# A change to a kernel

A Trainium2 kernel in raw Bass. Each change is traced through the code before it is run; then its result is given, and at the end why.

## The inputs

From the reference program:

~~~python
D_MODEL = 1024
BATCH = 1
SEQ = 256
DEPTH = 1
N_MEM = 256
DA_HEADS = 4
DA_HEAD_DIM = 64
DA_V_DIM = 2 * DA_HEAD_DIM
DA_WIDTH = DA_HEADS * 2 * DA_HEAD_DIM
ROPE_THETA = 10000.0
Q_BLOCK = 128
SSM_WIDTH = 512
SSM_GROUP = 16
SSM_GROUPS = SSM_WIDTH // SSM_GROUP
SSM_STATE = 64
X_HEADS = 4
X_HEAD_DIM = D_MODEL // X_HEADS
N_EXPERTS = 32
TOP_K = 4
D_FF = D_MODEL
SWIGLU_LIMIT = 7.0
SWIGLU_ALPHA = 1.702
MOE_BLOCK = 256
EPS = 1e-6
IN_WIDTH = 3 * DA_WIDTH + SSM_WIDTH + 2 * D_MODEL
IN_SPLITS = (DA_WIDTH, 2 * DA_WIDTH, 3 * DA_WIDTH, 3 * DA_WIDTH + SSM_WIDTH, 3 * DA_WIDTH + SSM_WIDTH + D_MODEL)
kernel_name = 'hybrid_diffattn_s5_moe_encoder_layer'
~~~

The reference program's inputs, by name, type and shape:

~~~text
x: float32 [1, 256, 1024]
mem: float32 [1, 256, 1024]
norm_mix_g: float32 [1, 1024]
w_in: float32 [1, 1024, 4096]
lambda_q1: float32 [1, 64]
lambda_k1: float32 [1, 64]
lambda_q2: float32 [1, 64]
lambda_k2: float32 [1, 64]
subln_g: float32 [1, 128]
ssm_a_re: float32 [1, 2, 32, 64]
ssm_a_im: float32 [1, 2, 32, 64]
ssm_log_dt: float32 [1, 2, 32]
ssm_b_re: float32 [1, 2, 32, 64, 16]
ssm_b_im: float32 [1, 2, 32, 64, 16]
ssm_c_re: float32 [1, 2, 32, 16, 64]
ssm_c_im: float32 [1, 2, 32, 16, 64]
ssm_d: float32 [1, 512]
w_glu: float32 [1, 512, 1024]
w_branch_attn: float32 [1, 512, 1024]
w_branch_ssm: float32 [1, 512, 1024]
w_mix_out: float32 [1, 1024, 1024]
norm_cross_g: float32 [1, 1024]
norm_mem_g: float32 [1, 1024]
w_xq: float32 [1, 1024, 1024]
w_xkv: float32 [1, 1024, 2048]
w_xo: float32 [1, 1024, 1024]
norm_ffn_g: float32 [1, 1024]
w_router: float32 [1, 1024, 32]
b_router: float32 [1, 32]
w_e1: float32 [1, 32, 1024, 2048]
b_e1: float32 [1, 32, 2048]
w_e2: float32 [1, 32, 1024, 1024]
b_e2: float32 [1, 32, 1024]
norm_final_g: float32 [1024]
~~~

## The kernel

This version passes the check below. Parts that the changes do not touch are left out, as marked.

~~~python
from contextlib import ExitStack
import concourse.bass as bass
from concourse import mybir
F32 = mybir.dt.float32
I32 = mybir.dt.int32
ALU = mybir.AluOpType
ACT = mybir.ActivationFunctionType
AX = mybir.AxisListType
P = 128
D = 1024
L = 256
KD = D // P
NT = L // P
HEADS = 4
DH = 64
WA = 512
G, NS, HG = 32, 64, 16
TC = 8
NC = L // TC
NE, TOPK = 32, 4
# ... lines 21 to 30 left out
STAGE = 4
C_ID = 0
C_UP = C_ID + P
C_ONE = C_UP + P
C_BLK = C_ONE + P
C_M16 = C_BLK + P
# ... lines 37 to 40 left out
C_END = C_TRI + NE
# ... lines 42 to 58 left out
def build(nc, T, out):
    ctx = ExitStack()
    with ctx:
        def sb(name, cols, parts=P, dt=F32):
            return ctx.enter_context(nc.sbuf_tensor(name, [parts, cols], dt))
        def sem(name):
            return ctx.enter_context(nc.semaphore(name))
        ring = sb("ring", 8 * 2048 + 8 * 1024)
        w1 = ring[:, 0:16384].rearrange("p (k n) -> p k n", k=KD)
        w2 = ring[:, 16384:24576].rearrange("p (k n) -> p k n", k=KD)
        s5w = ring[:, 0:8192].rearrange("p (c g t h) -> p c g t h", c=2, g=G, t=TC)
        s5b = ring[:, 8192:16384].rearrange("p (g c t h) -> p g c t h", g=G, c=2, t=TC)
        lin = ring[:, 8192:16384].rearrange("p (g c m) -> p g c m", g=G, c=2)
        toep = ring[:, 16384:20480].rearrange("p (g m) -> p g m", g=G)
        bsplit = ring[:, 20480:22528].rearrange("p (c g d h) -> p c g d h", c=2, g=G, d=2)
        zst = ring[:, 20480:22528].rearrange("p (k c g) -> p k c g", k=NC, c=2)
# ... lines 75 to 84 stand in the diff
        prep = ring[0:G, 8192:16384]
        stage = sb("stage", STAGE * 2048)
        slot = [stage[:, i * 2048:(i + 1) * 2048].rearrange("p (k n) -> p k n", k=4) for i in range(STAGE)]
        con = sb("con", C_END)
# ... lines 89 to 93 left out
        hnT = hnt[:, :].rearrange("p (k l) -> p k l", k=KD)
        a1 = sb("a1", 2048)
        a2 = sb("a2", 2048)
        t1, t2, t3 = sb("t1", 2048), sb("t2", 2048), sb("t3", 2048)
        gaT = a1[:, :].rearrange("p (k l) -> p k l", k=KD)
# ... lines 99 to 102 left out
        u4 = a2[:, 1024:2048].rearrange("p (t n) -> p t n", t=TC)
        u5 = a2[:, 0:1024].rearrange("p (a t h) -> p a t h", a=8, t=TC)
        qn = t1[:, 0:1024].rearrange("p (t n) -> p t n", t=NT)
# ... lines 106 to 120 stand in the diff
        ct = ct_[:, :].rearrange("p (c j n) -> p c j n", c=2, j=4)
        wi_ = sb("wi_", 1024)
        wpow = wi_[:, 0:512].rearrange("p (c t g) -> p c t g", c=2, t=TC)
        ipow = wi_[:, 512:1024].rearrange("p (c t g) -> p c t g", c=2, t=TC)
# ... lines 125 to 130 stand in the diff
        lam8 = sb("lam8", 2 * 2 * 2 * G)
        sm = sb("sm", 3 * NT * 4 + 8)
        idx = sb("idx", NE + EXTRA + 2, dt=I32)
        pt = [ctx.enter_context(nc.psum_tensor(f"pt{i}", [P, 1024], F32)) for i in range(4)]
        PA, PB, PC, PD = range(4)
# ... lines 136 to 150 stand in the diff
        s_w1 = [sem(f"w1_chunk{k}_loaded") for k in range(KD)]
        s_w2 = [sem(f"w2_pair{k}_loaded") for k in range(KD // 2)]
        m_sel = sem("block_selected"); m_selw = sem("block_weighted"); m_x = sem("block_gathered")
        m_xn = sem("block_tokens_copied"); m_xt = sem("block_tokens_turned"); m_xT = sem("block_tokens_ready")
        m_w1u = sem("w1_chunks_consumed"); m_w2u = sem("w2_pairs_consumed"); m_st = sem("scatter_transposed")
        m_gs = sem("scatter_ready"); m_g2 = sem("gate_clamped"); m_sig = sem("gate_sigmoid"); m_act = sem("hidden_ready")
        m_at = sem("hidden_turned"); m_hT = sem("hidden_turned_ready"); m_y = sem("y_ready"); m_v = sem("block_dve_step")
        m_sc = sem("scattered")
        cols = {"u": ("w_in", 3 * WA), "q": ("w_in", 0), "k": ("w_in", WA), "v": ("w_in", 2 * WA)}
        SLABS = [(n, *cols[n], D) for n in "uqkv"]
        for n, w, c0, rows, count in (("ga", "w_in", 4 * WA, D, 2), ("gs", "w_in", 6 * WA, D, 2), ("mk", "w_xkv", 0, D, 2),
                                      ("mv", "w_xkv", D, D, 2), ("ba", "w_branch_attn", 0, WA, 2), ("gl", "w_glu", 0, WA, 2),
# ... lines 163 to 172 stand in the diff
            src = w1_dram[0, k] if e is None else w1_dram[bass.ds(e, 1), k].rearrange("a p n -> p (a n)")
            eng.dma_start(w1[:, k, :], src).then_inc(s_w1[k], 16)
        def load_w2(eng, e, kk):
            if e is None:
                src = w2_dram[0, :, 2 * kk:2 * kk + 2, :]
            else:
                src = w2_dram[bass.ds(e, 1), :, 2 * kk:2 * kk + 2, :].rearrange("a p k n -> p (a k) n")
            eng.dma_start(w2[:, 2 * kk:2 * kk + 2, :], src).then_inc(s_w2[kk], 16)
# ... lines 181 to 199 left out
        msk = part(6336, NT * NE).rearrange("p (t e) -> p t e", t=NT)
# ... lines 201 to 205 left out
        gT = stage[0:NE, 6656:6656 + L]
        wr = uT_[:, 0:KD * NE].rearrange("p (k e) -> p k e", k=KD)
        nbx = part(7168, 2)[0:NE]
# ... lines 209 to 215 stand in the diff
        gffn = wi_[:, :]
        be2 = t2[0:NE, 0:D]
        brt = t1[:, 1024:1024 + NE]
        @block.sync
# ... lines 220 to 234 stand in the diff
                load(sp, None, k)
            def refill(it, e):
                for k in range(KD):
                    sp.wait_ge(m_w1u, KD * (it - 1) + k + 1)
                    load_w1(sp, e, k)
                for kk in range(KD // 2):
                    sp.wait_ge(m_w2u, (KD // 2) * (it - 1) + kk + 1)
# ... lines 242 to 244 left out
            sp.wait_ge(S["ovi"], 1)
# ... lines 246 to 249 left out
            sp.wait_ge(S["gfin"], NT)
            sp.dma_start(out.rearrange("a (t p) n -> p (a t) n", p=P), h3).then_inc(s_out, 16)
            sp.wait_ge(s_out, 16)
        @block.gpsimd
        def _(pool):
            steps = [0]
            def link(ins):
# ... lines 257 to 265 stand in the diff
            pool.dma_start(are, T["ssm_a_re"].rearrange("a d g p -> g (a d) p")).then_inc(s_small, 16)
# ... lines 267 to 272 stand in the diff
                    src = T[n][0, d].rearrange("(j a) h p -> (a h) j p", j=4)
                    pool.dma_start(dst, src).then_inc(s_craw, 16)
            for c, n in enumerate(("ssm_b_re", "ssm_b_im")):
                for d in range(2):
                    pool.dma_start(braw[d * NS:(d + 1) * NS, c], T[n][0, d].rearrange("g p h -> p g h")).then_inc(s_braw, 16)
            for i, n in enumerate(("lambda_q1", "lambda_k1", "lambda_q2", "lambda_k2")):
                pool.dma_start(lamb[:, i * DH:(i + 1) * DH], T[n].broadcast_to([P, DH])).then_inc(s_lamb, 16)
            pool.dma_start(st[:, 32:33], T["subln_g"].rearrange("a p -> p a"), allow_slow_non_contiguous=True).then_inc(s_dskip, 16)
            pool.dma_start(st[:, 36:40], T["ssm_d"].rearrange("a (j p) -> p (a j)", p=P),
                           allow_slow_non_contiguous=True).then_inc(s_dskip, 16)
# ... lines 283 to 286 left out
            for t in range(TC):
# ... lines 288 to 292 left out
                link(pool.tensor_tensor(tmp_p, cr, li, ALU.mult))
                link(pool.tensor_tensor(s5w[:, 1, :, t, :], cn, lr, ALU.mult))
                last = pool.tensor_tensor(s5w[:, 1, :, t, :], s5w[:, 1, :, t, :], tmp_p, ALU.subtract)
# ... lines 296 to 311 stand in the diff
            pool.wait_ge(S["xop"], 2)
            pool.dma_start(brt, T["b_router"].broadcast_to([P, NE])).then_inc(s_rt, 16)
            link(pool.memset(t3[:, :], 0.0))
            pool.dma_start(t3[0:NE, :], T["b_e1"].rearrange("a e n -> (a e) n")).then_inc(s_b1, 16)
            pool.dma_start(be2, T["b_e2"].rearrange("a e n -> (a e) n")).then_inc(s_b1, 16)
            pool.dma_start(gfin, T["norm_final_g"].rearrange("(a n) -> a n", a=1).broadcast_to([P, D])).then_inc(s_gf, 16)
# ... lines 318 to 322 left out
        def _(pe):
            readers = [[], [], [], []]
            slots_used = [0]
            def take(u, *who):
                for name, n in readers[u]:
                    pe.wait_ge(S[name], n)
                readers[u] = list(who)
            def turn(dst, src):
                n = src.shape[0]
                return pe.transpose(dst, src, ident[0:n, 0:n])
            def weights(slab):
                got = []
                while slots_used[0] < len(SLOT_USES) and SLOT_USES[slots_used[0]][0] == SLAB_NO[slab]:
                    i = slots_used[0]
                    pe.wait_ge(s_slot[i % STAGE], 16 * (i // STAGE + 1))
# ... lines 338 to 340 left out
            def natural(slab, u, xT, *who):
                ws = weights(slab)
                take(u, *who)
                for t in range(NT):
# ... lines 345 to 351 stand in the diff
                for m in range(4):
# ... lines 353 to 359 stand in the diff
                    take(u, ("tokv", 2 * norm + i + 1))
                    for k in range(4):
                        for t in range(NT):
                            last = turn(pt[u][:, L * k + P * t:L * k + P * (t + 1)],
# ... lines 364 to 372 stand in the diff
                for t in range(TC):
                    turn(pt[PC][:, (c * TC + t) * G:(c * TC + t + 1) * G], pw[:, c, t, :])
            for c in range(2):
                last = turn(pt[PC][:, 512 + c * G:512 + (c + 1) * G], prep[:, 4096 + c * P:4096 + (c + 1) * P])
            last.then_inc(S["tabp"], 1)
            pe.wait_ge(s_craw, 64)
            take(PD, ("cta", 1))
            for c in range(2):
# ... lines 381 to 387 stand in the diff
            take(PC, ("uta", 1))
            for a in range(8):
                last = turn(pt[PC][:, P * a:P * (a + 1)], u5[:, a])
            last.then_inc(S["utp"], 1)
            flipped("ga0", PA, hnT, ("gates", 1))
            for n, src, u in ((1, qn, PD), (2, kn, PC)):
                pe.wait_ge(S["rope"], n)
# ... lines 395 to 398 left out
                last.then_inc(S["qkp"], 1)
            def scores(h):
                take(PD, ("smx", h + 1), ("pex", 4 * (h + 1)))
# ... lines 402 to 408 stand in the diff
                pe.wait_ge(S["pwv"], h + 1)
                take(PC, ("wta", h + 1))
# ... lines 411 to 434 left out
            values(1)
            turn_probs(2)
# ... lines 437 to 448 stand in the diff
            for r in range(8):
                u, read = ((PB, "lta"), (PD, "ltv"))[r % 2]
                take(u, (read, r // 2 + 1))
                for i in range(8):
# ... lines 453 to 522 stand in the diff
            flipped("xq0", PC, hnT, ("xqa", 1))
            flipped("xq1", PD, hnT, ("xqa", 2))
            pe.wait_ge(S["mka"], 2)
            for i, u in enumerate((PA, PB)):
                pe.wait_ge(S["xqa"], i + 1)
# ... lines 528 to 669 left out
        def _(act):
# ... lines 671 to 677 left out
            def copy(dst, src):
                return act.activation(dst, src, ACT.Copy)
            def unit(u, pat=None, **kw):
                return pt[u][:, :] if pat is None else pt[u][:, :].rearrange(pat, **kw)
# ... lines 682 to 707 left out
            act.wait_ge(s_u4, 8 * 16)
            copy(u5, u4.rearrange("p t (a h) -> p a t h", a=8)).then_inc(S["u4r"], 1)
            slab_done(act, "v")
            copy(vn, unit(PB, "p (t n) -> p t n", t=NT)).then_inc(S["vev"], 1)
            act.wait_ge(S["utp"], 1)
            copy(uT_[:, :], unit(PC)).then_inc(S["uta"], 1)
            slab_done(act, "ga0")
            act.wait_ge(S["tabp"], 1)
            copy(a1[:, 0:1024], unit(PA)).then_inc(S["gates"], 1)
# ... lines 717 to 723 stand in the diff
                    act.wait_ge(S["wtp"], h)
                for c in range(2):
                    for t in range(NT):
                        i = 2 * c + t
                        act.activation(prob[:, c, t], pt[PD][:, 512 * c + L * t:512 * c + L * (t + 1)], ACT.Exp,
                                       bias=sm[:, i:i + 1], scale=DH ** -0.5, accum_out=sm[:, 8 + i:9 + i]).then_inc(S["pex"], 1)
            def copy_probs(h):
                act.wait_ge(S["wtp"], h + 1)
                if h >= 2:
                    act.wait_ge(S["pvp"], h - 1)
                copy(wT[:, h % 2], pt[PC][:, 0:512].rearrange("p (k l) -> p k l", k=NT)).then_inc(S["wta"], 1)
            exps(0)
            slab_done(act, "ga1")
            copy(a1[:, 1024:2048], unit(PB)).then_inc(S["gates"], 1)
# ... lines 738 to 740 left out
            copy(a2[:, 0:1024], unit(PB)).then_inc(S["gates"], 1)
            copy_probs(1)
            exps(2)
            slab_done(act, "gs1")
# ... lines 745 to 769 stand in the diff
            for t in range(NT):
                square(mn[:, t], t2[:, t * D:(t + 1) * D], 4 + t)
            root(4, 6, NT, D, 2 * NT)
            act.activation(a1[:, :], a1[:, :], ACT.Sigmoid)
            act.activation(a2[:, :], a2[:, :], ACT.Sigmoid).then_inc(S["sgm"], 1)
# ... lines 775 to 794 stand in the diff
            act.wait_ge(S["mh"], 2)
            for t in range(NT):
                square(h3[:, t], hnT_flat[:, t * D:(t + 1) * D], 8 + t)
            root(8, 10, NT, D, 3 * NT)
            for i, u in enumerate((PC, PD)):
                slab_done(act, f"xq{i}")
                copy(a2[:, 1024 * i:1024 * (i + 1)], unit(u)).then_inc(S["xqa"], 1)
            for i, u in enumerate((PA, PB)):
                act.wait_ge(S["xmx"], i + 1)
# ... lines 804 to 850 left out
        def _(dve):
            steps = [0]
            def link(ins):
                steps[0] += 1
                ins.then_inc(s_v, 1)
                dve.wait_ge(s_v, steps[0])
            def bc(x, shape):
                return x.to_broadcast(shape)
            def normed(norm, src, dst):
# ... lines 860 to 862 left out
                for t in range(NT):
                    dve.tensor_scalar(dst[:, t], src[:, t], st[:, col + 2 + t:col + 3 + t], None, ALU.mult).then_inc(S["normed"], 1)
            def gained(norm, units, dst):
                for i, u in enumerate(units):
                    dve.wait_ge(S["tokp"], 2 * norm + i + 1)
                    g = gains[:, norm * KD + 4 * i:norm * KD + 4 * i + 4].unsqueeze(2).to_broadcast([P, 4, L])
                    dve.tensor_tensor(dst[:, 4 * i:4 * i + 4], pt[u][:, :].rearrange("p (k l) -> p k l", k=4), g,
# ... lines 870 to 876 stand in the diff
                last = dve.tensor_tensor_reduce(lamb[:, 2 * i * DH:(2 * i + 1) * DH], lamb[:, 2 * i * DH:(2 * i + 1) * DH],
                                                lamb[:, (2 * i + 1) * DH:(2 * i + 2) * DH], 1.0, 0.0, ALU.mult, ALU.add,
                                                st[:, 41 + i:42 + i])
            last.then_inc(S["lamx"], 1)
# ... lines 881 to 900 left out
            def powers(a, b, n):
# ... lines 902 to 904 left out
                zr, zi = pwn[:, 0, a:a + n], pwn[:, 1, a:a + n]
# ... lines 906 to 935 left out
            for n, slab, u, dst in ((1, "q", PB, qn), (2, "k", PA, kn)):
                slab_done(dve, slab)
                for t in range(NT):
# ... lines 939 to 945 left out
                    last = dve.tensor_tensor(y[:, :, 1], rt1[:, :, 1], rt2[:, :, 0], ALU.add)
                    if t < NT - 1:
# ... lines 948 to 953 stand in the diff
                dve.tensor_copy(ipow[NS:P, c, 1:8], wpow[NS:P, c, 7:0:-1])
                dve.memset(ipow[0:NS, c, 7], 1.0 - c)
# ... lines 956 to 970 left out
            for lo, hi, t in ((0, NS, TC - 1), (NS, P, 0)):
                dve.tensor_copy(l8[lo:hi, 0, 0], wpow[lo:hi, 0, t])
# ... lines 973 to 991 stand in the diff
            link(dve.tensor_scalar(st[:, 45:46], st[:, 45:46], LAMBDA_INIT, None, ALU.subtract))
            link(dve.tensor_scalar(st[:, 33:34], st[:, 32:33], 1.0 - LAMBDA_INIT, None, ALU.mult))
            def row_max(h):
                dve.wait_ge(S["scp"], h + 1)
                link(dve.tensor_reduce(sm[:, 4:8], pt[PD][:, :].rearrange("p (i l) -> p i l", i=4), AX.X, ALU.max))
                dve.tensor_scalar(sm[:, 0:4], sm[:, 4:8], -DH ** -0.5, None, ALU.mult).then_inc(S["smx"], 1)
            def weigh(h):
# ... lines 999 to 1002 left out
                    link(dve.tensor_scalar(prob[:, 1, t], prob[:, 1, t], sm[:, 20 + t:21 + t], None, ALU.mult))
                for t in range(NT):
# ... lines 1005 to 1019 stand in the diff
            dve.tensor_reduce(st[:, 20:28], t1[:, 0:1024].rearrange("p (i e) -> p i e", i=8), AX.X, ALU.add).then_inc(S["ssq"], 1)
            dve.wait_ge(S["root"], 2)
# ... lines 1022 to 1047 stand in the diff
                link(dve.tensor_tensor(prod, l8, xst[:, k - 1].unsqueeze(2).to_broadcast([P, 2, 2, G]), ALU.mult))
                link(dve.tensor_tensor(prod[:, 0], prod[:, 0], prod[:, 1], ALU.add))
                last = dve.tensor_tensor(xst[:, k], prod[:, 0], zst[:, k], ALU.add)
                if k < NC - 1:
                    link(last)
            last.then_inc(S["scan"], 1)
            dve.wait_ge(S["scan"], 1)
            dve.memset(enter[0:NS, :, :, 0:1], 0.0)
            dve.memset(enter[NS:P, :, :, NC - 1:NC], 0.0)
            for c in range(2):
                last = dve.tensor_copy(enter[NS:P, c, :, 0:NC - 1],
# ... lines 1059 to 1071 stand in the diff
                                  ALU.mult).then_inc(S["bsv"], 1)
                dve.wait_ge(S["bsv"], 2 * i + 1)
                dve.tensor_tensor(a1[:, 1024 * i:1024 * (i + 1)], a1[:, 1024 * i:1024 * (i + 1)],
                                  a2[:, 1024 * i:1024 * (i + 1)], ALU.add).then_inc(S["bsv"], 1)
            def residual(prefix, units, done):
                for i, u in enumerate(units):
                    slab_done(dve, f"{prefix}{i}")
# ... lines 1079 to 1085 stand in the diff
                dve.wait_ge(S["xsp"], i + 1)
                link(dve.tensor_reduce(sm[:, 24:28], pt[u][:, :].rearrange("p (i l) -> p i l", i=4), AX.X, ALU.max))
                dve.tensor_scalar(sm[:, 4 * i:4 * i + 4], sm[:, 24:28], -(D // HEADS) ** -0.5, None, ALU.mult).then_inc(S["xmx"], 1)
                dve.wait_ge(S["xmx"], i + 1)
            for i in range(2):
                dve.wait_ge(S["xex"], 4 * (i + 1))
# ... lines 1092 to 1108 left out
                dve.tensor_tensor(msk[:, t], lg[:, t], rep[:, t], ALU.not_equal).then_inc(S["msk"], 1)
# ... lines 1110 to 1196 left out
def kernel(**inputs):
# ... lines 1198 to 1202 left out
    arrays, T = {}, {}
    for name in _INS:
        a = _np.ascontiguousarray(inputs[name])
        arrays[f"in_{name}"] = a
        T[name] = nc.dram_tensor(f"in_{name}", a.shape, _mybir.dt.from_np(a.dtype), kind="ExternalInput").ap()
    arrays["consts"] = constants()
    T["consts"] = nc.dram_tensor("consts", (P, C_END), F32, kind="ExternalInput").ap()
# ... lines 1210 to 1213 left out
~~~

## The check

Each version is built for the chip and then run in the instruction-level simulator with its race detector on. The run must end, and the outputs must be finite and agree with the reference within bounds. A version can fail by a data race, a semaphore race, a deadlock, NaN or inf, wrong values, a read of memory that it has not written, or a refusal by the build. The simulator fills memory that was never written with NaN and refuses most reads of bytes that still belong to an earlier tile.

## Change 1, to the kernel above

~~~diff
--- before.py
+++ after.py
@@ -75,10 +75,9 @@
         bbar = ring[:, 22528:23552].rearrange("p (c g h) -> p c g h", c=2, g=G)
         tmp_v = ring[:, 23552:24064].rearrange("p (g h) -> p g h", g=G)
         tmp_p = ring[:, 24064:24576].rearrange("p (g h) -> p g h", g=G)
-        taps_t = ring[:, 23552:24576].rearrange("p (d g h) -> p d g h", d=2, g=G)
+        zk = ring[:, 22528:24576].rearrange("p (a n) -> p a n", a=8)
         xst = ring[:, 22528:24576].rearrange("p (k c g) -> p k c g", k=NC, c=2)
         enter = ring[:, 8192:10240].rearrange("p (c g k) -> p c g k", c=2, g=G)
-        yg = ring[:, 10240:11264].rearrange("p (a n) -> p a n", a=8)
         craw = ring[:, 16384:17408].rearrange("p (c j m) -> p c j m", c=2, j=4)
         braw = ring[:, 17408:18432].rearrange("p (c g h) -> p c g h", c=2, g=G)
         y4 = ring[:, 11264:12288].rearrange("p (t a h) -> p t a h", t=TC, a=8)
@@ -106,15 +105,17 @@
         kn = t1[:, 1024:2048].rearrange("p (t n) -> p t n", t=NT)
         vn = t2[:, 0:1024].rearrange("p (t n) -> p t n", t=NT)
         qT = t2[:, 1024:2048].rearrange("p (h l) -> p h l", h=HEADS)
-        kT = t3[:, 0:1024].rearrange("p (h l) -> p h l", h=HEADS)
+        kT0 = t3[:, 0:1024].rearrange("p (h l) -> p h l", h=HEADS)
         wT = t3[:, 1024:2048].rearrange("p (b k l) -> p b k l", b=2, k=NT)
         prob = t1[:, 0:1024].rearrange("p (c t l) -> p c t l", c=2, t=NT)
         on = t1[:, 1024:2048].rearrange("p (t h e) -> p t h e", t=NT, h=HEADS)
         memT = t1[:, :].rearrange("p (k l) -> p k l", k=KD)
         mkT = t2[:, :].rearrange("p (k l) -> p k l", k=KD)
         mn = t3[:, :].rearrange("p (t n) -> p t n", t=NT)
-        taps = sb("taps", 4 * 272)
-        ksr = taps[:, :].rearrange("p (j n) -> p j n", j=4)
+        big = sb("big", 1024 + 4 * HG)
+        kT1 = big[:, 0:1024].rearrange("p (h l) -> p h l", h=HEADS)
+        tap0 = big[:, 1024:].rearrange("p (j h) -> p j h", j=4)
+        taps = t1[:, 1024:2048].rearrange("p (a n) -> p a n", a=8)
         uT_ = sb("uT_", 1024)
         uT = uT_[:, :].rearrange("p (a n) -> p a n", a=8)
         ct_ = sb("ct_", 1024)
@@ -125,6 +126,7 @@
         oT = wi_[:, :].rearrange("p (h l) -> p h l", h=HEADS)
         yT = ct_[:, :].rearrange("p (j l) -> p j l", j=4)
         osT = uT_[:, :].rearrange("p (j l) -> p j l", j=4)
+        graw = ring[0:4 * KD, 16384:16384 + P]
         gains = sb("gains", 4 * KD)
         st = sb("st", 64)
         lamb = sb("lamb", 4 * DH)
@@ -136,15 +138,15 @@
         taps_dram = nc.dram_tensor("taps_dram", [G, HG, 272], F32, kind="Internal").ap()
         s_con = sem("const_loaded"); s_x = sem("x_loaded"); s_gain = sem("gains_loaded"); s_small = sem("s5_small_loaded")
         s_braw = sem("b_loaded"); s_craw = sem("c_loaded"); s_lamb = sem("lambda_loaded"); s_mem = sem("mem_loaded")
-        s_u4 = sem("u4_regrouped"); s_tapw = sem("taps_written"); s_toep = sem("toeplitz_loaded")
+        s_u4 = sem("u4_regrouped"); s_tapw = sem("taps_written"); s_tap0 = sem("lag0_taps_written"); s_toep = sem("toeplitz_loaded")
         s_rt = sem("router_loaded"); s_b1 = sem("expert_bias_loaded"); s_gf = sem("final_gain_loaded")
         s_out = sem("out_written"); s_dskip = sem("d_loaded")
         s_slot = [sem(f"slot{i}_loaded") for i in range(STAGE)]
-        s_slab = sem("slabs_done")
+        s_used = sem("slots_used")
         s_v = sem("dve_step"); s_a = sem("act_step"); s_p = sem("pool_step")
         names = """root epsv ssq u4r usb dtl mag red trig tabsrc tabp taba bspl vev utp uta ctp cta scp smx pex pwv wtp wta pvp on
-            otp ota lamx laml bp s5wd k1p k1a k0p ktr kra kse ltp lta ltv zp zva zvv scan enta entv mka mva
-            sgm bav yp ygel ytp yta gls osv bsv mh xqa xsp xmx xex xpn xtp xta xop xoa xh lgp lgv lex msk
+            otp ota lamx laml bp s5wd kp kta k0p kse kz ltp lta ltv zp zka zkv ztp zva zvv scan enta entv mka mva
+            sgm bav yp ygel ytp graw yta gls osv bsv mh xqa xsp xmx xex xpn xtp xta xop xoa xh lgp lgv lex msk
             rkp rkv gdv gdp gda cup cuv ovp ovi acci hn3 gfin accd rope gates qkp qka sumsq normed tokp
             tokv""".split()
         S = {n: sem(n) for n in names}
@@ -163,10 +165,12 @@
                                       ("bs", "w_branch_ssm", 0, WA, 2), ("mx", "w_mix_out", 0, D, 2),
                                       ("xq", "w_xq", 0, D, 2), ("xo", "w_xo", 0, D, 2)):
             SLABS += [(f"{n}{i}", w, c0 + WA * i, rows) for i in range(count)]
+        SLABS.insert([s[0] for s in SLABS].index("gl1"), SLABS.pop([s[0] for s in SLABS].index("ba1")))
         SLAB_NO = {s[0]: i for i, s in enumerate(SLABS)}
         SLOT_USES = [(i, w, r, c) for i, (_, w, c, rows) in enumerate(SLABS) for r in range(0, rows, WA)]
+        SLAB_END = {n: sum(u[0] <= i for u in SLOT_USES) for n, i in SLAB_NO.items()}
         def slab_done(eng, name):
-            eng.wait_ge(s_slab, SLAB_NO[name] + 1)
+            eng.wait_ge(s_used, SLAB_END[name])
         w1_dram = T["w_e1"].rearrange("a e (k p) n -> (a e) k p n", p=P)
         w2_dram = T["w_e2"].rearrange("a e (k p) n -> (a e) p k n", p=P)
         def load_w1(eng, e, k):
@@ -209,7 +213,7 @@
         blk = part(7176, 2 * EXTRA + 1)[0:NE]
         p2 = a1[:, :].rearrange("p (h t l) -> p h t l", h=HEADS, t=NT)
         p2T = t1[:, :].rearrange("p (h k l) -> p h k l", h=HEADS, k=NT)
-        glu_flat = taps[:, 0:1024]
+        glu_flat = big[:, 0:1024]
         hnT_flat = hnt[:, :]
         gfin = t1[:, 0:D]
         be1 = t3
@@ -220,15 +224,17 @@
         def _(sp):
             sp.dma_start(h3, T["x"].rearrange("a (t p) n -> p (a t) n", p=P)).then_inc(s_x, 16)
             sp.dma_start(con[:, :], T["consts"]).then_inc(s_con, 16)
+            for i, n in enumerate(("norm_mix_g", "norm_mem_g", "norm_cross_g", "norm_ffn_g")):
+                sp.dma_start(graw[i * KD:(i + 1) * KD], T[n].rearrange("a (k p) -> (a k) p", p=P)).then_inc(s_gain, 16)
             pre = [(load_w1, k) for k in range(KD)] + [(load_w2, k) for k in range(KD // 2)]
             for i, (slab, w, r, c) in enumerate(SLOT_USES):
                 if i >= STAGE:
-                    sp.wait_ge(s_slab, SLOT_USES[i - STAGE][0] + 1)
+                    sp.wait_ge(s_used, i - STAGE + 1)
                 src = T[w][0, r:r + WA, c:c + WA].rearrange("(k p) n -> p k n", p=P)
                 sp.dma_start(slot[i % STAGE], src).then_inc(s_slot[i % STAGE], 16)
                 if slab >= SLAB_NO["mx0"] and pre:
                     if len(pre) == KD + KD // 2:
-                        sp.wait_ge(S["ytp"], 2)
+                        sp.wait_ge(S["ytp"], 1)
                     load, k = pre.pop(0)
                     load(sp, None, k)
             for load, k in pre:
@@ -257,9 +263,6 @@
                 steps[0] += 1
                 ins.then_inc(s_p, 1)
                 pool.wait_ge(s_p, steps[0])
-            for i, n in enumerate(("norm_mix_g", "norm_mem_g", "norm_cross_g", "norm_ffn_g")):
-                pool.dma_start(gains[:, i * KD:(i + 1) * KD], T[n].rearrange("a (k p) -> p (a k)", p=P),
-                               allow_slow_non_contiguous=True).then_inc(s_gain, 16)
             are = prep[:, 0:128].rearrange("p (d m) -> p d m", d=2)
             aim = prep[:, 128:256].rearrange("p (d m) -> p d m", d=2)
             ldt = prep[:, 256:258]
@@ -267,6 +270,7 @@
             pool.dma_start(aim, T["ssm_a_im"].rearrange("a d g p -> g (a d) p")).then_inc(s_small, 16)
             pool.dma_start(ldt, T["ssm_log_dt"].rearrange("a d g -> g (a d)"),
                            allow_slow_non_contiguous=True).then_inc(s_small, 16)
+            pool.wait_ge(S["graw"], 1)
             for c, n in enumerate(("ssm_c_re", "ssm_c_im")):
                 for d in range(2):
                     dst = craw[:, c, :, d * NS:(d + 1) * NS]
@@ -296,16 +300,15 @@
                 if t < TC - 1:
                     link(last)
             last.then_inc(S["s5wd"], 1)
-            pool.wait_ge(S["pvp"], HEADS)
-            pool.dma_start(mn, T["mem"].rearrange("a (t p) n -> p (a t) n", p=P)).then_inc(s_mem, 16)
             pool.wait_ge(S["kse"], 1)
-            pool.wait_ge(S["kra"], 1)
-            for j in range(4):
-                pool.dma_start(taps_dram[8 * j:8 * j + 8].rearrange("a h n -> (a h) n"), ksr[:, j, :]).then_inc(s_tapw, 16)
-            pool.wait_ge(s_tapw, 64)
+            pool.dma_start(taps_dram[:, :, 128:144].rearrange("(j a) h n -> (a h) j n", j=4), tap0).then_inc(s_tap0, 16)
+            pool.wait_ge(s_tap0, 16)
+            pool.wait_ge(s_tapw, 8 * 16)
             for t in range(TC):
                 pool.dma_start(toep[HG * t:HG * (t + 1)],
                                taps_dram[:, :, HG * (TC - t):HG * (TC - t) + P].rearrange("g h n -> h g n")).then_inc(s_toep, 16)
+            pool.wait_ge(S["pvp"], HEADS)
+            pool.dma_start(mn, T["mem"].rearrange("a (t p) n -> p (a t) n", p=P)).then_inc(s_mem, 16)
             slab_done(pool, "bs1")
             pool.dma_start(gffn, T["norm_ffn_g"].broadcast_to([P, D])).then_inc(s_gf, 16)
             pool.dma_start(wr, T["w_router"].rearrange("a (k p) e -> p (a k) e", p=P)).then_inc(s_rt, 16)
@@ -345,7 +348,8 @@
                     for k in range(4 * len(ws)):
                         last = pe.matmul(pt[u][:, 512 * t:512 * t + 512], xT[:, k, t * P:(t + 1) * P],
                                          ws[k // 4][:, k % 4, :], start=(k == 0), stop=(k == 4 * len(ws) - 1))
-                last.then_inc(s_slab, 1)
+                        if t == NT - 1 and k % 4 == 3:
+                            last.then_inc(s_used, 1)
             def flipped(slab, u, xT, *who):
                 ws = weights(slab)
                 take(u, *who)
@@ -353,7 +357,8 @@
                     for k in range(4 * len(ws)):
                         last = pe.matmul(pt[u][:, L * m:L * m + L], ws[k // 4][:, k % 4, m * P:(m + 1) * P], xT[:, k, :],
                                          start=(k == 0), stop=(k == 4 * len(ws) - 1))
-                last.then_inc(s_slab, 1)
+                        if m == 3 and k % 4 == 3:
+                            last.then_inc(s_used, 1)
             def turn_tokens(src, units, norm):
                 pe.wait_ge(S["normed"], NT * (norm + 1))
                 for i, u in enumerate(units):
@@ -364,9 +369,13 @@
                                         src[:, t, P * (4 * i + k):P * (4 * i + k + 1)])
                     last.then_inc(S["tokp"], 1)
             pe.wait_ge(s_con, 16)
+            pe.wait_ge(s_gain, 64)
+            turn(pt[PA][:, 0:4 * KD], graw).then_inc(S["graw"], 1)
+            readers[PA] = [("tokv", 1)]
             turn_tokens(xn, (PC, PD), 0)
             pe.wait_ge(S["tokv"], 2)
             natural("u", PA, hnT, ("usb", 1))
+            natural("q", PB, hnT, ("rope", 1))
             pe.wait_ge(S["tabsrc"], 1)
             take(PC, ("taba", 1))
             for c in range(2):
@@ -381,7 +390,6 @@
                 for j in range(4):
                     last = turn(pt[PD][:, (4 * c + j) * P:(4 * c + j + 1) * P], craw[:, c, j, :])
             last.then_inc(S["ctp"], 1)
-            natural("q", PB, hnT, ("rope", 1))
             natural("k", PA, hnT, ("rope", 2))
             natural("v", PB, hnT, ("vev", 1))
             pe.wait_ge(S["u4r"], 1)
@@ -402,7 +410,7 @@
                 for t in range(NT):
                     for c in range(2):
                         last = pe.matmul(pt[PD][:, 512 * c + L * t:512 * c + L * (t + 1)],
-                                         qT[DH * c:DH * (c + 1), h, P * t:P * (t + 1)], kT[DH * c:DH * (c + 1), h, :],
+                                         qT[:, h, P * t:P * (t + 1)], (kT0, kT1)[c][:, h, :],
                                          start=True, stop=True)
                 last.then_inc(S["scp"], 1)
             def turn_probs(h):
@@ -437,12 +445,19 @@
             scores(3)
             pe.wait_ge(S["s5wd"], 1)
             pe.wait_ge(S["bspl"], 1)
-            take(PB, ("k1a", 1))
-            for g in range(G):
+            take(PB, ("kta", 1))
+            for a in range(8):
                 for c in range(2):
-                    last = pe.matmul(pt[PB][:, 2 * HG * g:2 * HG * (g + 1)], s5w[:, c, g], bsplit[:, c, g],
+                    for j in range(4):
+                        last = pe.matmul(pt[PB][32 * j:32 * (j + 1), P * a:P * (a + 1)], bsplit[:, c, 8 * j + a],
+                                         s5w[:, c, 8 * j + a], start=(c == 0), stop=(c == 1))
+            last.then_inc(S["kp"], 1)
+            take(PC, ("kse", 1))
+            for j in range(4):
+                for c in range(2):
+                    last = pe.matmul(pt[PC][:, P * j:P * (j + 1)], bbar[:, c, 8 * j:8 * j + 8], ct[:, c, j],
                                      start=(c == 0), stop=(c == 1))
-            last.then_inc(S["k1p"], 1)
+            last.then_inc(S["k0p"], 1)
             values(2)
             turn_probs(3)
             pe.wait_ge(S["bp"], 1)
@@ -453,70 +468,63 @@
                     last = turn(pt[u][:, P * i:P * (i + 1)], s5b[:, 4 * r + i // 2, i % 2])
                 last.then_inc(S["ltp"], 1)
             values(3)
-            take(PC, ("kse", 1))
-            for j in range(4):
-                for c in range(2):
-                    last = pe.matmul(pt[PC][:, P * j:P * (j + 1)], bbar[:, c, 8 * j:8 * j + 8], ct[:, c, j],
-                                     start=(c == 0), stop=(c == 1))
-            last.then_inc(S["k0p"], 1)
             pe.wait_ge(S["lta"], 4)
             pe.wait_ge(S["ltv"], 4)
-            for c, u in enumerate((PB, PD)):
-                take(u, ("zva", c + 1), ("zvv", c + 1))
-                for g in range(G):
-                    last = pe.matmul(pt[u][:, NC * g:NC * (g + 1)], lin[:, g, c], uT[:, g % 8, NC * (g // 8):NC * (g // 8 + 1)],
-                                     start=True, stop=True)
+            for i, (u, read) in enumerate(((PB, "zka"), (PD, "zkv"))):
+                take(u, (read, 1))
+                for a in range(4 * i, 4 * i + 4):
+                    for j in range(4):
+                        last = pe.matmul(pt[u][32 * j:32 * (j + 1), L * (a % 4):L * (a % 4 + 1)], uT[:, a, NC * j:NC * (j + 1)],
+                                         lin[:, 8 * j + a].rearrange("p c m -> p (c m)"), start=True, stop=True)
                 last.then_inc(S["zp"], 1)
-            pe.wait_ge(S["k1a"], 1)
-            take(PA, ("kra", 1))
-            for d in range(2):
-                for j in range(4):
-                    last = turn(pt[PA][:, P * (4 * d + j):P * (4 * d + j + 1)], taps_t[:, d, 8 * j:8 * j + 8])
-            last.then_inc(S["ktr"], 1)
             pe.wait_ge(S["on"], 2)
             take(PC, ("ota", 1))
             for h in range(HEADS):
                 for t in range(NT):
                     last = turn(pt[PC][:, L * h + P * t:L * h + P * (t + 1)], on[:, t, h])
             last.then_inc(S["otp"], 1)
+            for i, (u, read) in enumerate(((PB, "zka"), (PD, "zkv"))):
+                pe.wait_ge(S[read], 1)
+                take(u, ("zva", 2 * i + 2), ("zvv", 2 * i + 2))
+                for a in range(4 * i, 4 * i + 4):
+                    for c in range(2):
+                        n = 2 * (a % 4) + c
+                        last = turn(pt[u][:, P * n:P * (n + 1)], zk[:, a, P * c:P * (c + 1)])
+                last.then_inc(S["ztp"], 1)
             turn_tokens(mn, (PA, PB), 1)
             pe.wait_ge(S["tokv"], 4)
             flipped("mk0", PC, memT, ("mka", 1))
             flipped("mk1", PD, memT, ("mka", 2))
             natural("mv0", PA, memT, ("mva", 1))
-            natural("mv1", PB, memT, ("mva", 2))
-            pe.wait_ge(S["ota"], 1)
-            flipped("ba0", PC, oT, ("bav", 1))
-            flipped("ba1", PD, oT, ("bav", 2))
             pe.wait_ge(s_toep, TC * 16)
             pe.wait_ge(S["enta"], 2)
             pe.wait_ge(S["entv"], 1)
-            take(PA, ("ygel", 1))
-            for g in range(G):
-                a, j = g % 8, g // 8
-                dst = pt[PA][:, P * a + NC * j:P * a + NC * (j + 1)]
-                pe.matmul(dst, toep[:, g], uT[:, a, NC * j:NC * (j + 1)], start=True, stop=False)
-                pe.matmul(dst, s5w[:, 0, g], enter[:, 0, g], start=False, stop=False)
-                last = pe.matmul(dst, s5w[:, 1, g], enter[:, 1, g], start=False, stop=True)
+            take(PB, ("ygel", 1))
+            for a in range(8):
+                for i in range(3):
+                    for j in range(4):
+                        g = 8 * j + a
+                        lhsT = uT[:, a, NC * j:NC * (j + 1)] if i == 0 else enter[:, i - 1, g]
+                        rhs = toep[:, g] if i == 0 else s5w[:, i - 1, g].rearrange("p t h -> p (t h)")
+                        last = pe.matmul(pt[PB][32 * j:32 * (j + 1), P * a:P * (a + 1)], lhsT, rhs, start=(i == 0), stop=(i == 2))
             last.then_inc(S["yp"], 1)
+            natural("mv1", PC, memT, ("mva", 2))
             pe.wait_ge(S["ygel"], 1)
-            take(PB, ("yta", 1))
-            for a in range(8):
-                last = turn(pt[PB][:, P * a:P * (a + 1)], yg[:, a])
+            take(PD, ("yta", 1))
+            for t in range(TC):
+                last = turn(pt[PD][:, P * t:P * (t + 1)], y4[:, t])
             last.then_inc(S["ytp"], 1)
+            pe.wait_ge(S["ota"], 1)
+            flipped("ba0", PA, oT, ("bav", 1))
             pe.wait_ge(S["yta"], 1)
-            take(PA, ("yta", 2))
-            for t in range(TC):
-                last = turn(pt[PA][:, P * t:P * (t + 1)], y4[:, t])
-            last.then_inc(S["ytp"], 1)
-            pe.wait_ge(S["yta"], 2)
             flipped("gl0", PC, yT, ("osv", 1))
             flipped("gl1", PD, yT, ("gls", 1))
+            flipped("ba1", PB, oT, ("bav", 2))
             pe.wait_ge(S["osv"], 1)
             flipped("bs0", PA, osT, ("bsv", 2))
-            flipped("bs1", PB, osT, ("bsv", 4))
+            flipped("bs1", PC, osT, ("bsv", 4))
             pe.wait_ge(S["bsv"], 4)
-            natural("mx0", PC, gaT, ("mh", 1))
+            natural("mx0", PB, gaT, ("mh", 1))
             natural("mx1", PD, gaT, ("mh", 2))
             turn_tokens(xn, (PA, PB), 2)
             pe.wait_ge(S["tokv"], 6)
@@ -717,7 +725,9 @@
             act.wait_ge(S["qkp"], 1)
             copy(t2[:, 1024:2048], unit(PD)).then_inc(S["qka"], 1)
             act.wait_ge(S["qkp"], 2)
-            copy(t3[:, 0:1024], unit(PC)).then_inc(S["qka"], 1)
+            act.wait_ge(S["kz"], 1)
+            copy(t3[0:DH, 0:1024], pt[PC][0:DH, :])
+            copy(big[DH:P, 0:1024], pt[PC][DH:P, :]).then_inc(S["qka"], 1)
             def exps(h):
                 act.wait_ge(S["smx"], h + 1)
                 if h:
@@ -745,25 +755,29 @@
             copy(a2[:, 1024:2048], unit(PB)).then_inc(S["gates"], 1)
             copy_probs(2)
             exps(3)
-            act.wait_ge(S["k1p"], 1)
-            act.wait_ge(S["bp"], 1)
-            for d in range(2):
-                last = copy(taps_t[:, d], unit(PB, "p (g d h) -> p d g h", g=G, d=2)[:, d])
-            last.then_inc(S["k1a"], 1)
+            act.wait_ge(S["kp"], 1)
+            copy(t1[:, 1024:2048], unit(PB)).then_inc(S["kta"], 1)
+            act.wait_ge(S["kta"], 1)
+            for j in range(4):
+                for d in range(2):
+                    act.dma_start(taps_dram[8 * j:8 * j + 8, :, 144 * d:144 * d + P].rearrange("a h n -> h a n"),
+                                  taps[32 * j + HG * d:32 * j + HG * (d + 1)]).then_inc(s_tapw, 16)
             copy_probs(3)
             for r in range(0, 8, 2):
                 act.wait_ge(S["ltp"], r + 1)
                 copy(ring[:, 8192 + 1024 * r:8192 + 1024 * (r + 1)], unit(PB)).then_inc(S["lta"], 1)
             act.wait_ge(S["ssq"], 1)
             root(20, 46, 8, 2 * DH)
-            for c, u in enumerate((PB, PD)):
-                act.wait_ge(S["zp"], c + 1)
-                if c == 0:
-                    act.wait_ge(S["k1p"], 1)
-                copy(zst[0:NS, :, c, :], pt[u][0:NS, :].rearrange("p (g k) -> p k g", g=G)).then_inc(S["zva"], 1)
-            act.wait_ge(S["ktr"], 1)
-            copy(ksr[:, :, 144:272], pt[PA][:, 512:1024].rearrange("p (j n) -> p j n", j=4))
-            copy(ksr[:, :, 0:128], pt[PA][:, 0:512].rearrange("p (j n) -> p j n", j=4)).then_inc(S["kra"], 1)
+            act.wait_ge(S["zp"], 1)
+            act.wait_ge(S["k0p"], 1)
+            act.wait_ge(S["kse"], 1)
+            copy(ring[:, 22528:23552], unit(PB)).then_inc(S["zka"], 1)
+            for i, u in enumerate((PB, PD)):
+                act.wait_ge(S["ztp"], i + 1)
+                for c in range(2):
+                    src = pt[u][0:NS, :].rearrange("p (a c j k) -> p c k j a", a=4, c=2, j=4)[:, c]
+                    dst = zst[0:NS, :, c, :].rearrange("p k (j a) -> p k j a", j=4)[:, :, :, 4 * i:4 * i + 4]
+                    copy(dst, src).then_inc(S["zva"], 1)
             act.wait_ge(S["otp"], 1)
             act.activation(wi_[:, :], unit(PC), ACT.Copy, scale=st[:, 33:34]).then_inc(S["ota"], 1)
             act.wait_ge(s_mem, 16)
@@ -775,20 +789,19 @@
             for i, u in enumerate((PC, PD)):
                 slab_done(act, f"mk{i}")
                 copy(t2[:, 1024 * i:1024 * (i + 1)], unit(u)).then_inc(S["mka"], 1)
-            for i, u in enumerate((PA, PB)):
-                slab_done(act, f"mv{i}")
-                copy(mn[:, :, 512 * i:512 * (i + 1)], unit(u, "p (t n) -> p t n", t=NT)).then_inc(S["mva"], 1)
+            slab_done(act, "mv0")
+            copy(mn[:, :, 0:512], unit(PA, "p (t n) -> p t n", t=NT)).then_inc(S["mva"], 1)
             act.wait_ge(S["scan"], 1)
             for c in range(2):
                 copy(enter[0:NS, c, :, 1:NC], xst[0:NS, 0:NC - 1, c, :].rearrange("p k g -> p g k")).then_inc(S["enta"], 1)
             act.wait_ge(S["yp"], 1)
-            act.activation(yg, unit(PA, "p (a n) -> p a n", a=8), ACT.Gelu_apprx_tanh).then_inc(S["ygel"], 1)
+            act.activation(y4, unit(PB, "p (a t h) -> p t a h", a=8, t=TC), ACT.Gelu_apprx_tanh).then_inc(S["ygel"], 1)
+            slab_done(act, "mv1")
+            copy(mn[:, :, 512:1024], unit(PC, "p (t n) -> p t n", t=NT)).then_inc(S["mva"], 1)
             act.wait_ge(S["ytp"], 1)
-            copy(y4, unit(PB, "p (a t h) -> p t a h", a=8, t=TC)).then_inc(S["yta"], 1)
-            act.wait_ge(S["ytp"], 2)
             for j in range(4):
                 last = copy(yT[:, j].rearrange("p (k t) -> p t k", t=TC),
-                            unit(PA, "p (t j k) -> p j t k", t=TC, j=4)[:, j])
+                            unit(PD, "p (t j k) -> p j t k", t=TC, j=4)[:, j])
             last.then_inc(S["yta"], 1)
             slab_done(act, "gl1")
             act.activation(glu_flat, unit(PD), ACT.Sigmoid).then_inc(S["gls"], 1)
@@ -870,7 +883,8 @@
                                       ALU.mult).then_inc(S["tokv"], 1)
             dve.memset(st[:, 60:61], EPS).then_inc(S["epsv"], 1)
             normed(0, h3, xn)
-            dve.wait_ge(s_gain, 64)
+            dve.wait_ge(S["graw"], 1)
+            link(dve.tensor_copy(gains[:, :], pt[PA][:, 0:4 * KD]))
             gained(0, (PC, PD), hnT)
             dve.wait_ge(s_lamb, 64)
             for i in range(2):
@@ -948,6 +962,8 @@
                         link(last)
                 last.then_inc(S["rope"], 1)
                 dve.wait_ge(S["rope"], n)
+            dve.memset(big[0:DH, 0:1024], 0.0)
+            dve.memset(t3[DH:P, 0:1024], 0.0).then_inc(S["kz"], 1)
             dve.wait_ge(S["taba"], 1)
             for c in range(2):
                 dve.tensor_copy(ipow[0:NS, c, 0:7], wpow[0:NS, c, 6::-1])
@@ -973,19 +989,6 @@
                 dve.tensor_copy(l8[lo:hi, 1, 1], wpow[lo:hi, 0, t])
                 dve.tensor_copy(l8[lo:hi, 0, 1], wpow[lo:hi, 1, t])
                 link(dve.tensor_scalar(l8[lo:hi, 1, 0], wpow[lo:hi, 1, t], -1.0, None, ALU.mult))
-            dve.wait_ge(S["tabp"], 1)
-            for t in range(TC):
-                ir, ii = (ipow[:, c, t, :].unsqueeze(2).to_broadcast([P, G, HG]) for c in range(2))
-                zr, zi = s5b[:, :, 0, t], s5b[:, :, 1, t]
-                link(dve.tensor_tensor(tmp_v, bbar[:, 0], ir, ALU.mult))
-                link(dve.tensor_tensor(zr, bbar[:, 1], ii, ALU.mult))
-                link(dve.tensor_tensor(zr, tmp_v, zr, ALU.subtract))
-                link(dve.tensor_tensor(tmp_v, bbar[:, 1], ir, ALU.mult))
-                link(dve.tensor_tensor(zi, bbar[:, 0], ii, ALU.mult))
-                last = dve.tensor_tensor(zi, tmp_v, zi, ALU.add)
-                if t < TC - 1:
-                    link(last)
-            last.then_inc(S["bp"], 1)
             dve.wait_ge(S["laml"], 1)
             dve.wait_ge(s_dskip, 32)
             link(dve.tensor_tensor(st[:, 45:46], st[:, 44:45], st[:, 43:44], ALU.subtract))
@@ -1005,15 +1008,44 @@
                     last = dve.scalar_tensor_tensor(prob[:, 0, t], prob[:, 0, t], sm[:, 16 + t:17 + t], prob[:, 1, t],
                                                     ALU.mult, ALU.add)
                 last.then_inc(S["pwv"], 1)
-            for h in range(HEADS):
+            def way_in(times):
+                for t in times:
+                    ir, ii = (ipow[:, c, t, :].unsqueeze(2).to_broadcast([P, G, HG]) for c in range(2))
+                    zr, zi = s5b[:, :, 0, t], s5b[:, :, 1, t]
+                    link(dve.tensor_tensor(tmp_v, bbar[:, 0], ir, ALU.mult))
+                    link(dve.tensor_tensor(zr, bbar[:, 1], ii, ALU.mult))
+                    link(dve.tensor_tensor(zr, tmp_v, zr, ALU.subtract))
+                    link(dve.tensor_tensor(tmp_v, bbar[:, 1], ir, ALU.mult))
+                    link(dve.tensor_tensor(zi, bbar[:, 0], ii, ALU.mult))
+                    last = dve.tensor_tensor(zi, tmp_v, zi, ALU.add)
+                    if t < TC - 1:
+                        link(last)
+                    else:
+                        last.then_inc(S["bp"], 1)
+                        dve.wait_ge(S["bp"], 1)
+            dve.wait_ge(S["tabp"], 1)
+            for h, times in enumerate((range(0, 3), range(3, 6), range(6, TC), ())):
                 row_max(h)
                 weigh(h)
+                way_in(times)
+            dve.wait_ge(S["k0p"], 1)
+            k0 = tmp_v.rearrange("p (j a) h -> p j a h", j=4)
+            bm = con[:, C_BLK:C_BLK + P].rearrange("p (a h) -> p a h", a=8).unsqueeze(1).to_broadcast([P, 4, 8, HG])
+            link(dve.tensor_tensor(k0, pt[PC][:, 0:512].rearrange("p (j a h) -> p j a h", j=4, a=8), bm, ALU.mult))
+            k0s = lamb[:, 0:64].rearrange("p (j h) -> p j h", j=4)
+            link(dve.tensor_reduce(k0s, k0.rearrange("p j a h -> p j h a"), AX.X, ALU.add))
+            for j in range(4):
+                last = dve.scalar_tensor_tensor(tap0[:, j], con[:, C_M16:C_M16 + HG], st[:, 36 + j:37 + j],
+                                                k0s[:, j], ALU.mult, ALU.add)
+            last.then_inc(S["kse"], 1)
             for r in range(1, 8, 2):
                 dve.wait_ge(S["ltp"], r + 1)
                 dve.tensor_copy(ring[:, 8192 + 1024 * r:8192 + 1024 * (r + 1)], pt[PD][:, :]).then_inc(S["ltv"], 1)
+            dve.wait_ge(S["zp"], 2)
+            dve.tensor_copy(ring[:, 23552:24576], pt[PD][:, :]).then_inc(S["zkv"], 1)
             dve.wait_ge(S["pvp"], HEADS)
             dve.wait_ge(S["wtp"], HEADS)
-            dve.wait_ge(S["qkp"], 2)
+            dve.wait_ge(s_tapw, 8 * 16)
             dve.tensor_copy(t1[:, 1024:2048], pt[PA][:, :]).then_inc(S["on"], 1)
             dve.wait_ge(S["on"], 1)
             link(dve.tensor_tensor(t1[:, 0:1024], t1[:, 1024:2048], t1[:, 1024:2048], ALU.mult))
@@ -1022,26 +1054,16 @@
             link(dve.reciprocal(st[:, 46:54], st[:, 46:54]))
             dve.tensor_tensor(on, on, st[:, 46:54].rearrange("p (t h) -> p t h", t=NT).unsqueeze(3)
                               .to_broadcast([P, NT, HEADS, P]), ALU.mult).then_inc(S["on"], 1)
-            dve.wait_ge(S["k0p"], 1)
-            k0 = t1[:, 0:512].rearrange("p (j a h) -> p j a h", j=4, a=8)
-            bm = con[:, C_BLK:C_BLK + P].rearrange("p (a h) -> p a h", a=8).unsqueeze(1).to_broadcast([P, 4, 8, HG])
-            link(dve.tensor_tensor(k0, pt[PC][:, 0:512].rearrange("p (j a h) -> p j a h", j=4, a=8), bm, ALU.mult))
-            k0s = t1[:, 512:576].rearrange("p (j h) -> p j h", j=4)
-            link(dve.tensor_reduce(k0s, k0.rearrange("p j a h -> p j h a"), AX.X, ALU.add))
-            for j in range(4):
-                last = dve.scalar_tensor_tensor(ksr[:, j, 128:144], con[:, C_M16:C_M16 + HG], st[:, 36 + j:37 + j],
-                                                k0s[:, j], ALU.mult, ALU.add)
-            last.then_inc(S["kse"], 1)
-            for c, u in enumerate((PB, PD)):
-                dve.wait_ge(S["zp"], c + 1)
-                src = pt[u][NS:P, :].rearrange("p (g k) -> p k g", g=G)
-                dve.tensor_copy(zst[NS:P, :, c, :], src[:, ::-1, :]).then_inc(S["zvv"], 1)
+            for i, u in enumerate((PB, PD)):
+                dve.wait_ge(S["ztp"], i + 1)
+                for c in range(2):
+                    src = pt[u][NS:P, :].rearrange("p (a c j k) -> p c k j a", a=4, c=2, j=4)[:, c]
+                    dst = zst[NS:P, :, c, :].rearrange("p k (j a) -> p k j a", j=4)[:, :, :, 4 * i:4 * i + 4]
+                    dve.tensor_copy(dst, src[:, ::-1]).then_inc(S["zvv"], 1)
             normed(1, mn, mn)
             gained(1, (PA, PB), memT)
-            dve.wait_ge(S["zva"], 2)
-            dve.wait_ge(S["zvv"], 2)
-            dve.wait_ge(S["ktr"], 1)
-            dve.wait_ge(S["k0p"], 1)
+            dve.wait_ge(S["zva"], 4)
+            dve.wait_ge(S["zvv"], 4)
             link(dve.tensor_copy(xst[:, 0], zst[:, 0]))
             prod = lam8[:, 128:256].rearrange("p (f c g) -> p f c g", f=2, c=2)
             for k in range(1, NC):
@@ -1059,13 +1081,15 @@
                                        xst[NS:P, NC - 2::-1, c, :].rearrange("p k g -> p g k"))
             last.then_inc(S["entv"], 1)
             dve.wait_ge(S["sgm"], 1)
-            for i, u in enumerate((PC, PD)):
+            def gate_attention(i, u):
                 slab_done(dve, f"ba{i}")
                 dve.tensor_tensor(a1[:, 1024 * i:1024 * (i + 1)], a1[:, 1024 * i:1024 * (i + 1)], pt[u][:, :],
                                   ALU.mult).then_inc(S["bav"], 1)
+            gate_attention(0, PA)
             dve.wait_ge(S["gls"], 1)
             dve.tensor_tensor(uT_[:, :], glu_flat, pt[PC][:, :], ALU.mult).then_inc(S["osv"], 1)
-            for i, u in enumerate((PA, PB)):
+            gate_attention(1, PB)
+            for i, u in enumerate((PA, PC)):
                 slab_done(dve, f"bs{i}")
                 dve.wait_ge(S["bav"], i + 1)
                 dve.tensor_tensor(a2[:, 1024 * i:1024 * (i + 1)], a2[:, 1024 * i:1024 * (i + 1)], pt[u][:, :],
@@ -1079,7 +1103,7 @@
                     hs = h3[:, :, 512 * i:512 * (i + 1)]
                     dve.tensor_tensor(hs, hs, pt[u][:, :].rearrange("p (t n) -> p t n", t=NT), ALU.add).then_inc(S[done], 1)
                 dve.wait_ge(S[done], 2)
-            residual("mx", (PC, PD), "mh")
+            residual("mx", (PB, PD), "mh")
             normed(2, h3, xn)
             gained(2, (PA, PB), hnT)
             for i, u in enumerate((PA, PB)):
~~~

### Trace

1. Hunks in order.
 - Views: `zk` replaces `taps_t` in ring 22528:24576 and `yg` goes. `kT` splits into `kT0` (t3) and `kT1` (`big`). `tap0` sits in `big` 1024:1088, `taps` in t1 1024:2048, `graw` in ring rows 0:32, columns 16384:16512.
 - Semaphores: `s_slab` becomes `s_used` (per slot). `s_tap0`, `kp`, `kta`, `kz`, `zka`, `zkv`, `ztp` and `graw` are added; `k1p`, `k1a`, `ktr` and `kra` go.
 - Slabs: `ba1` moves; `SLAB_END` is added.
 - Sync: gain loads, slot waits, `ytp` 1.
 - Pool: gain loads removed, `graw` wait, tap0 store, `mn` load moved later.
 - PE: gain transpose, early `q`, full-K scores, `k0p` moved, `kp`, z and y with operands swapped, `ztp`, new unit order.
 - ACT: split k copy, tap DMAs, `zka`, `zva`, gelu straight to `y4`.
 - DVE: gains copy, `kz` memsets, `way_in` split, early `kse`, `zkv`, `zvv`, gate order.

2. Slab order. In `SLABS.insert(index of gl1, SLABS.pop(ba1))` the index is taken first. With u=0, `ba0`=12, `ba1`=13, `gl0`=14 and `gl1`=15, the index is 15. The pop makes `gl1` 14 and `bs0` 15; inserting at 15 puts `ba1` between them. PE issues `ba0, gl0, gl1, ba1, bs0`, which matches what `weights` needs. `q` still follows `u`.

3. Slot counting. `u` has rows 1024, so two slots. At t=1, k=3 `s_used` becomes 1, at k=7 it becomes 2; `SLAB_END["u"]`=2. Slot use 4 waits for `i - STAGE + 1` = 1, the last reader of slot 0. A 512-row slab increments once at m=3, k=3, its last matmul. The Trainium skill's TensorE page says matmuls complete in program order, so the count means those reads are done.

4. Gains. Four loads reach `s_gain` 64, PE waits 64 and `s_con`, then transposes [32,128] into PA 0:32. DVE waits `graw` 1, copies with `link`, then uses `gains`. Could `natural("u", PA…)` overwrite PA? `readers[PA] = [("tokv", 1)]` is waited first, and `tokv` 1 follows the linked copy. Could craw overwrite `graw`? Pool has `wait_ge(S["graw"], 1)` before the loads.

5. Scores. DVE zeroes `big[0:64]` and `t3[64:128, 0:1024]` and increments `kz`; ACT waits `kz`, writes the other halves, then increments `qka` to 2. Each matmul now contracts 128 rows with the foreign 64 zeroed, so the product equals the old half contraction. All of `qT` is written from PD. PE's `qka` wait is in left-out lines. The memset comes after `rope` 2 on DVE; what else used t3 earlier is not printed.

6. Tap matmuls. For a=0, c=0, j=0..3 the outputs are PB partitions 32j, columns 0:128; `start` on c=0, add on c=1. Does j=1's start clear j=0's bits? The PSUM page makes the zero region bank × quadrant, and each j is its own quadrant. For a=1 the start clears bits of finished columns only, leaving data. M = 2·16 = 32 and start partitions 0/32/64/96 are legal column tiles. Operands: `bsplit` after `bspl`, `s5w` after `s5wd`.

7. Tap layout. Row 32j+16d+h, column 128a+(t h). ACT copies PB to t1 1024:2048, waits `kta`, and stores `taps[32j+16d: +16]` to `[8j:8j+8, :, 144d:144d+128]` as h a n. So d=0 fills 0:128 and d=1 fills 144:272, as `ksr` did. `tap0` fills 128:144 with (a h) rows and j columns. The three ranges cover 272 without overlap. Eight DMAs give `s_tapw` 128; Pool waits `s_tap0` 16 and `s_tapw` 128 before reading `taps_dram`.
 - Is t1 1024:2048 free? `kn` was read before `qkp` 2, which ACT waited. `on` overwrites it only after DVE's `wait_ge(s_tapw, 8 * 16)`.

8. Lag-0 step. PE's `k0p` now precedes the `bp` wait. Its `bbar` writer must precede `bspl`, since `bsplit` splits that tensor; the writer lines are left out, but the later `way_in` only reads `bbar`. PC is taken after `wta` 3. DVE writes `k0` into `tmp_v` (its own scratch, previous steps linked or closed by `bp`) and `k0s` into `lamb`, whose products were consumed long before. `take(PC, ("kse", 1))` keeps `turn_probs(3)` off PC until the read is done.

9. Deadlock question around heads. `turn_probs(3)` waits `kse`; `kse` follows `weigh(3)`, which needs `exps(3)`, which needs `smx` 4 and `scores(3)`, issued before `kp`. ACT reaches `exps(3)` after `copy_probs(2)`, which needs `turn_probs(2)`, hence `weigh(2)`, ahead of the last `way_in`. Then `bp` is already up when PE waits for it. Next, `zkv` needs `zp` 2, which needs `lta` 4 and `ltv` 4, both before ACT's `ssq` wait. DVE then raises `ssq`, ACT does the root and `zka`. PE waits for `on` 2 and only later for `zka`. No cycle.

10. z path. Row (j,k), column 256·(a%4)+(c m); PB has a=0..3, PD a=4..7. ACT's `zka` writes 22528:23552 over `bbar` after `k0p` and `kse`, so its PE and DVE reads are over. DVE's `zkv` writes 23552:24576 over `tmp_v`/`tmp_p`: Pool finished at `s5wd`, which lies before `zp` through PE. Transposes n=2(a%4)+c give columns (a c j k). For i=0, c=1 the ACT view yields k j a, into groups 8j+0..3; for i=1, groups 8j+4..7. DVE reverses k for partitions 64:128. ACT and DVE read the same unit together, but in different quadrants. `zst` overlies `bsplit`, read before `kp`. `xst` overlies `zk`: DVE waits `zva` 4 and `zvv` 4, both after the transposes.

11. y path. `enter` lies over `lin`; `scan` follows `ztp`, after all `zp` matmuls. Each quadrant accumulates i=0,1,2 with `start` at i=0; no other start hits that bank × quadrant until a+1. Output (j k) × (a t h) is what the dropped transpose of `yg` produced. Gelu is elementwise, so rearranging into `y4` changes nothing. `yT` from PD "(t j k)" gives feature 128j+16a+h. One `ytp` remains, and sync waits for 1: this covers `y4`, `enter`, `s5w`, `toep` and, through `enta`/`entv`, `xst`.

12. Units afterwards. mv0 PA, y PB (after `tokv` 4), mv1 PC (after `mka` 1), y4 PD (after `mka` 2), ba0 PA (`mva` 1), gl0 PC (`mva` 2), gl1 PD (`yta` 1), ba1 PB (`ygel` 1), bs0 PA (`bav` 1), bs1 PC (`osv` 1), mx0 PB (`bav` 2), mx1 PD (`gls` 1). DVE reads PA, PC, PB, then `(PA, PC)`, then `(PB, PD)`: all agree. `osT` replaces `uT` only after `gls`, past the y matmuls. `glu_flat` overwrites `kT1` after the last scores.

13. Pool's `mn` load still follows `pvp` 4, so t3's `kT0` and `wT` are dead. `big` has 1088 columns, as `taps` had. The oT write over `wi_` follows `bp` and `s5wd` through PE.

14. No fault was found. The riskiest new access is `zk` over `bbar` and the scratch, closed by `act.wait_ge(S["kse"], 1)` and `dve.wait_ge(S["zp"], 2)`. What remains open is t3's earlier use and waits in unprinted lines. The forecast is a pass.

Verdict before the run: it passes the check (chance of passing: 83 in 100).

### Result

The version passed the check.

## Why change 1 passed

A near version deadlocked:

~~~text
DeadlockException: Deadlock detected!
simulate(): machine quiescent with 19 timeline(s) still parked — deadlock:
  core 0 I-117: parked on SemWait { wait: SyncWait { sync_type: semaphore, id: 180, ant_name: Some("ytp"), wait_mode: sem_ge_imm, wait_value: Some(2), wait_reg: None }, receive_overhead_ns: 0 }
  core 0 I-1484: parked on SemWait { wait: SyncWait { sync_type: semaphore, id: 120, ant_name: Some("slot3_loaded"), wait_mode: sem_ge_imm, wait_value: Some(128), wait_reg: None }, receive_overhead_ns: 12 }
[cut]
~~~

From that version to this one:

~~~diff
--- before.py
+++ after.py
@@ -235,5 +235,5 @@
                 if slab >= SLAB_NO["mx0"] and pre:
                     if len(pre) == KD + KD // 2:
-                        sp.wait_ge(S["ytp"], 2)
+                        sp.wait_ge(S["ytp"], 1)
                     load, k = pre.pop(0)
                     load(sp, None, k)
~~~

The change turns `y4` straight after the gelu and drops the separate `yg` transposes. Only one `.then_inc(S["ytp"], 1)` remains on PE, so `ytp` never exceeds 1. The sync queue must follow: `sp.wait_ge(S["ytp"], 1)`.

The near version kept 2. Its message shows I-117 parked on `ytp` at 2 and another instruction parked on `slot3_loaded` at 128. The numbers fit: `mx0` holds slot uses 30 and 31. Sync loads use 30, enters the `pre` branch and parks before loading use 31. That use is in slot 31 % 4 = 3, and its wait is 16·(31//4+1) = 128. So I-1484 is likely PE's wait for the second half of `mx0`.

The lower count still protects the ring. The preload overwrites `s5w`, `enter`, `y4`, `toep` and `xst`. The increment sits on the last transpose of `y4`, which PE issues after waiting `ygel`; that follows `yp`, which ends the matmuls reading `s5w`, `toep` and `enter`. `xst` was read before `enta` and `entv`. The skill's TensorE page has matmuls complete in program order. The rule, from the code and the message: a wait may not exceed the increments that remain.

On a chip. No chip run of this version is shown, and a pass in the simulator leaves that open.

The trace in hindsight. The forecast was right. Step 11 decided it: "One `ytp` remains, and sync waits for 1", with the list of ring buffers that this count covers. Step 9's search for a cycle treats the heads and the z path, not the sync queue; step 11 supplies that part. Recounted: `ba1` inserted at 15, eight tap DMAs giving 128, `big` of 1088 columns, `zva` and `zvv` each reaching 4. Steps 5, 8 and 14 rested on left-out lines (PE's `qka` wait, the writer of `bbar`, earlier use of t3); the pass settles these for the simulator only.

To carry over. When a change removes one of two producers that increment a semaphore, recount its increments against every remaining wait, including those on a queue that only issues loads, and check that the lowered count still follows the last read of the bytes it guards.
